# A change to a kernel

A Trainium2 kernel in raw Bass. Each change is traced through the code before it is run; then its result is given, and at the end why.

## The inputs

From the reference program:

~~~python
D_MODEL = 1024
BATCH = 1
SEQ = 128
DEPTH = 1
DEC_BATCH = 1
DEC_SEQ = 1024
PAST_LEN = 256
GRID_W = 64
MIX_WIDTH = D_MODEL
HG_WIDTH = MIX_WIDTH // 2
HG_HEAD_DIM = 128
HG_HEADS = HG_WIDTH // HG_HEAD_DIM
ATT_WIDTH = MIX_WIDTH - HG_WIDTH
HEAD_DIM = 64
N_HEADS = ATT_WIDTH // HEAD_DIM
N_KV_HEADS = 2
KV_WIDTH = N_KV_HEADS * HEAD_DIM
IN_WIDTH = 5 * HG_WIDTH + ATT_WIDTH + 2 * KV_WIDTH
D_FF = 128 * ((8 * D_MODEL // 3 + 127) // 128)
CHUNK = 16
Q_BLOCK = 128
ROPE_THETA = 10000.0
N_MOD = 9
ALPHA = (2.0 * DEPTH) ** 0.25
BETA = (8.0 * DEPTH) ** -0.25
LN_EPS = 1e-6
RMS_EPS = 1e-6
f32 = jnp.float32
kernel_name = "hymba_hgrn2_gqa_macaron_deepnorm_prefix_dit_step"
_drawn_inputs = setup_inputs
def setup_inputs(seed: int = 0) -> dict:
    key = jax.random.key(seed)
    ks = jax.random.split(key, 24)
    nrm = lambda k, shape, scale: scale * jax.random.normal(k, shape, f32)
    d = D_MODEL
    col_scale = jnp.ones((IN_WIDTH,), f32)
    col_scale = col_scale.at[HG_WIDTH:2 * HG_WIDTH].set(BETA).at[IN_WIDTH - KV_WIDTH:].set(BETA)
    return {
        "x_prompt": nrm(ks[0], (BATCH, SEQ, d), 1.0),
        "x_sample": nrm(ks[1], (DEC_BATCH, DEC_SEQ, d), 1.0),
        "cache_k": nrm(ks[2], (DEC_BATCH, DEPTH, PAST_LEN, N_KV_HEADS, HEAD_DIM), 1.0),
        "cache_v": nrm(ks[3], (DEC_BATCH, DEPTH, PAST_LEN, N_KV_HEADS, HEAD_DIM), 0.5),
        "state_hgrn_fwd": nrm(ks[4], (DEC_BATCH, DEPTH, HG_HEADS, HG_HEAD_DIM, HG_HEAD_DIM), 0.5),
        "state_hgrn_bwd": nrm(ks[5], (DEC_BATCH, DEPTH, HG_HEADS, HG_HEAD_DIM, HG_HEAD_DIM), 0.5),
        "c": nrm(ks[6], (DEC_BATCH, d), 1.0),
        "c_ctx": nrm(ks[7], (d,), 1.0),
        "w_mod": nrm(ks[8], (DEPTH, d, N_MOD * d), 0.5 * d ** -0.5),
        "b_mod": nrm(ks[9], (DEPTH, N_MOD * d), 0.02),
        "w_ffn1_in": nrm(ks[10], (DEPTH, d, 2 * D_FF), BETA * d ** -0.5),
        "w_ffn1_out": nrm(ks[11], (DEPTH, D_FF, d), BETA * D_FF ** -0.5),
        "w_ffn2_in": nrm(ks[12], (DEPTH, d, 2 * D_FF), BETA * d ** -0.5),
        "w_ffn2_out": nrm(ks[13], (DEPTH, D_FF, d), BETA * D_FF ** -0.5),
        "w_in": nrm(ks[14], (DEPTH, d, IN_WIDTH), d ** -0.5) * col_scale,
        "w_out": nrm(ks[15], (DEPTH, MIX_WIDTH, d), BETA * MIX_WIDTH ** -0.5),
        "q_norm_g": 1.0 + nrm(ks[16], (DEPTH, HEAD_DIM), 0.05),
        "k_norm_g": 1.0 + nrm(ks[17], (DEPTH, HEAD_DIM), 0.05),
        "hg_norm_g": 1.0 + nrm(ks[18], (DEPTH, HG_WIDTH), 0.05),
        "lb_logits_fwd": nrm(ks[19], (DEPTH + 1, HG_WIDTH), 0.5),
        "lb_logits_bwd": nrm(ks[20], (DEPTH + 1, HG_WIDTH), 0.5),
        "ln_g": 1.0 + nrm(ks[21], (DEPTH, 3, d), 0.05),
        "ln_b": nrm(ks[22], (DEPTH, 3, d), 0.02),
    }
def setup_inputs(seed=0):
    import zlib
    import numpy as np
    out = dict(_drawn_inputs(seed))
    spreads = {}
    factors = {'cache_k': 8.0,
     'cache_v': 8.0,
     'state_hgrn_fwd': 8.0,
     'state_hgrn_bwd': 8.0,
     'w_ffn1_in': 3.286,
     'w_ffn1_out': 3.288,
     'w_ffn2_in': 3.384,
     'w_ffn2_out': 3.376,
     'q_norm_g': 8.0,
     'hg_norm_g': 8.0}
    for name, (base, spread) in spreads.items():
        noise = np.random.default_rng([zlib.crc32(name.encode()), seed]).standard_normal(out[name].shape)
        drawn = base * np.exp(spread * noise) if base else spread * noise
        out[name] = __import__('jax').numpy.asarray(drawn.astype(out[name].dtype))
    for name, factor in factors.items():
        out[name] = (out[name] * factor).astype(out[name].dtype)
    return out
~~~

## The kernel

This version passes the check below. Parts that the changes do not touch are left out, as marked.

~~~python
from contextlib import ExitStack
import numpy as np
import concourse.bass as bass
from concourse import mybir
ALU = mybir.AluOpType
ACT = mybir.ActivationFunctionType
F32 = mybir.dt.float32
F16 = mybir.dt.float16
F32R = mybir.dt.float32r
I32 = mybir.dt.int32
AX_X = mybir.AxisListType.X
P = 128
D = 1024
KT = D // P
N_LAT, N_CTX = 1024, 128
TOK = N_LAT + N_CTX
NT = TOK // P
CTX_T = N_LAT // P
CH = 384
NCH = TOK // CH
# ... lines 21 to 23 left out
GB = 2
NG = NB // GB
HGW = 512
HGH = 4
NH, NKV, DH = 8, 2, 64
# ... lines 29 to 35 left out
EXPONENT = 0x7F800000
FULL = 2.0 ** -14
TINY = 1e-30
SCAN = 32
NSC = TOK // SCAN
LSC = N_LAT // SCAN
C_BMOD, C_LNG, C_LNB, C_C, C_CCTX, C_LBF, C_LBB, C_HGN, C_END = 0, 72, 96, 120, 128, 136, 144, 152, 156
# ... lines 43 to 49 stand in the diff
    def __call__(self, name, shape, dt=F32):
        size = int(np.prod(shape[1:])) * (2 if dt == F16 else 4)
        t = self.nc.alloc_sbuf_tensor_at(name, shape, dt, offset=self.at)
        self.at += (size + 31) // 32 * 32
        assert self.at <= self.nc.sbuf_usable_end, (name, self.at, self.nc.sbuf_usable_end)
        return t
class Chain:
    def __init__(self, eng, sem):
        self.eng, self.sem, self.n = eng, sem, 0
# ... lines 59 to 62 left out
class LoopChain(Chain):
    def begin(self, i, per, before=0):
# ... lines 65 to 69 left out
    def end(self):
# ... lines 71 to 77 left out
def largest(nc, out, x):
    return nc.vector.tensor_reduce(out, x, AX_X, ALU.max, apply_absolute_value=True)
class Feed:
    def __init__(self, K, ctx, nc, tag, src, tmp, banks, scale_i, shift_i, chunks=((0, 3), (3, 6), (6, 9))):
        self.K, self.nc, self.src, self.tmp, self.banks = K, nc, src, tmp, banks
        self.scale_i, self.shift_i, self.chunks = scale_i, shift_i, chunks
        sem = lambda n: K.semaphore(f"{tag}_{n}")
        self.turned, self.affine, self.hi, self.lo = sem("turned"), sem("affine"), sem("feed_hi"), sem("feed_lo")
# ... lines 86 to 98 left out
    def scale_pieces(self, act, c, *pieces):
        K, nc, nb = self.K, self.nc, len(self.banks)
        a0, wide = self.chunks[c][0] * P, (self.chunks[c][1] - self.chunks[c][0]) * P
        cuts = [(0, wide, 0)] if self.chunks[c][1] < NT else [(0, wide - P, 0), (wide - P, wide, 1)]
        for k in pieces:
# ... lines 104 to 107 left out
            for a, b, v in cuts:
                last = nc.scalar.activation(self.tmp[n % 2][:, a:b], self.banks[n % nb][:, a:b], ACT.Identity,
                                            bias=K.mod[:, self.shift_i * KT + k, v:v + 1],
                                            scale=K.mod[:, self.scale_i * KT + k, v:v + 1])
# ... lines 112 to 114 left out
    def scale(self, act, chunks=None):
# ... lines 116 to 118 left out
        K, nc = self.K, self.nc
# ... lines 120 to 127 left out
class Modulation:
# ... lines 129 to 132 left out
    def __init__(self, K, nc, place, banks):
        self.K, self.nc = K, nc
        sem = lambda n: K.semaphore(f"mod_{n}")
        self.rows1, self.rows2 = place("param_rows_1", [P, P]), place("param_rows_2", [C_END - P, P])
        self.silu = place("silu_cond", [P, KT, 2])
        self.pick = place("row_pick", [P, 2, 4, 4])
        self.row = place("gate_row", [4, 512])
        self.ncol = place("mod_scratch", [P, 16, 2])
        self.bounds = place("mod_bounds", [P, 8])
        self.ring_at = place.at
        self.ring = [place(f"w_mod_{i}", [P, 2, D]) for i in range(4)]
        self.acc = place("mod_sums", [P, 2, D])
        self.base = place("mod_row_base", [P, D])
        tmp = [place(f"mod_tmp_{i}", [P, CH]) for i in range(2)]
        self.feed = Feed(K, None, nc, "mod", K.Y, tmp, banks[4:7], 1, 0)
        self.p_col, self.p_mod, self.p_spread = banks[0], banks[1], banks[2]
        self.p_late, self.p_row, self.p_bound = banks[7][:, 3 * P:3 * P + 64], banks[6], banks[7][:, 3 * P:4 * P]
        self.rows_in, self.ident_ok, self.cols_t, self.cols_ok, self.silu_ok = (
            sem(n) for n in ("rows_in", "ident_ok", "cols_turned", "cols_ok", "silu_ok"))
        self.w_in = [sem(f"w_in_{i}") for i in range(4)]
        self.w_used, self.chain, self.mod_ok, self.x_in = (sem(n) for n in ("w_used", "chain", "mod_ok", "x_in"))
        self.bound_ok, self.bound_spread = sem("bounds_ready"), sem("bounds_spread")
        self.base_zero, self.base_in, self.picked, self.stepped = (
            sem(n) for n in ("row_base_zeroed", "row_base_loaded", "row_pick", "stepped"))
        self.summed, self.row_copied, self.row_out, self.late_read, self.late_ok = (
            sem(n) for n in ("summed", "row_copied", "rows_stored", "late_columns_read", "late_scaled"))
        self.w_mod = K.w_mod[0].rearrange("(k p) n -> p k n", p=P)
    def load_parameters(self, sp):
        K, rows1, rows2 = self.K, self.rows1, self.rows2
# ... lines 162 to 178 left out
    def load_late(self, sp, n):
        m, k = self.ORDER[n // 4], 2 * (n % 4)
        if n < 4:
            sp.wait_ge(self.w_used, n + 5)
        else:
            sp.wait_ge(self.stepped, 4 * (n - 3))
        sp.dma_start(self.ring[n % 4][:], self.w_mod[:, k:k + 2, m * D:(m + 1) * D]).then_inc(self.w_in[n % 4], 16)
# ... lines 186 to 199 left out
        nc, K = self.nc, self.K
        link = Chain(gp, self.picked)
# ... lines 202 to 211 left out
        nc, K = self.nc, self.K
# ... lines 213 to 253 left out
        K = self.K
# ... lines 255 to 267 left out
        nc, K = self.nc, self.K
        self.link = link = Chain(dve, self.chain)
# ... lines 270 to 278 left out
        nc, K, link, bounds = self.nc, self.K, self.link, self.bounds
# ... lines 280 to 314 left out
        nc, K, M, link, bounds, ncol = self.nc, self.K, self.K.mod, self.link, self.bounds, self.ncol
# ... lines 316 to 341 left out
        nc, K, link, bounds = self.nc, self.K, self.link, self.bounds
# ... lines 343 to 349 left out
class Projections:
    CHUNKS = ((0, 1), (1, 3), (3, 6), (6, 9))
    W, NP, NH10 = 256, 3, NH + NKV
    def __init__(self, K, nc, place, banks, ring_at, odd_at, out_at):
        self.K, self.nc = K, nc
        W, NP, NH10 = self.W, self.NP, self.NH10
        sem = lambda n: K.semaphore(f"qkv_{n}")
        fixed = lambda name, shape, at, dt=F32: nc.alloc_sbuf_tensor_at(name, shape, dt, offset=at)
        self.raw = [fixed(f"qkv_w_raw_{m}", [P, KT, W], ring_at + 8192 * m) for m in range(NP)]
# ... lines 359 to 361 left out
        self.part = [fixed(f"ffn1_gated_{i}", [P, D], out_at + 4096 * i) for i in range(2)]
# ... lines 363 to 366 left out
        self.gate = place("ffn1_gate_rows", [P, 2, D])
        self.rmax, self.wmax, self.wq, self.ws, self.winv = (
            place(f"qkv_w_{n}", [P, NP]) for n in ("row_max", "max", "unit", "scale", "inverse"))
        self.st, self.mv, self.rs = place("ffn1_stats", [P, 2, 6]), place("ffn1_meanvar", [P, NT, 2]), place("ffn1_rstd", [P, NT])
        self.ss, self.half = place("qkv_square_sums", [P, NT, NH10]), place("minus_half", [P, NH10])
        tmp = [fixed(f"qkv_feed_{i}", [P, CH], ring_at + 8192 + 1536 * i) for i in range(2)]
        self.feed = Feed(K, None, nc, "qkv", K.Y, tmp, banks[0:3], 4, 3, self.CHUNKS)
        self.banks, self.p_spread = [banks[3], banks[7]], banks[6]
        self.raw_in, self.w_max, self.w_spread, self.w_scale, self.w_hi, self.w_lo = (
            sem(n) for n in ("w_loaded", "w_max", "w_max_spread", "w_scaled", "w_hi", "w_lo"))
        self.gates, self.res, self.res_used = sem("gates_loaded"), [sem("residual_even"), sem("residual_odd")], sem("residual_used")
# ... lines 378 to 384 left out
        wv = self.K.w_mix[0].rearrange("(k p) n -> p k n", p=P)
# ... lines 386 to 400 left out
        K = self.K
# ... lines 402 to 419 left out
        nc, K, feed, W = self.nc, self.K, self.feed, self.W
# ... lines 421 to 478 left out
        nc, K, W, feed = self.nc, self.K, self.W, self.feed
# ... lines 480 to 522 left out
        nc, link = self.nc, self.link
# ... lines 524 to 533 left out
        self.link = Chain(dve, self.chain)
# ... lines 535 to 541 left out
    def vector(self, dve, py, hq, y_ready, y_added, done):
        nc, K, Y, feed, link, NH10 = self.nc, self.K, self.K.Y, self.feed, self.link, self.NH10
# ... lines 544 to 558 left out
        def unit(t):
            dve.wait_ge(self.bn, t + 1)
            dve.wait_ge(self.rstd, t + 1)
            nc.vector.tensor_scalar(Y[:, t, :], Y[:, t, :], self.mv[:, t, 0:1], self.rs[:, t:t + 1],
                                    ALU.subtract, ALU.mult).then_inc(self.z, 1)
# ... lines 564 to 566 left out
        def turned(t):
# ... lines 568 to 575 left out
            A, B = self.ra[:].rearrange("p (h d) -> p h d", d=DH), self.rb[:].rearrange("p (h c s e) -> p h c s e", h=NH10, c=2, s=2)
# ... lines 577 to 637 left out
    def pool(self, gp):
        nc = self.nc
        link = Chain(gp, self.pchain)
        link(nc.gpsimd.memset(self.half[:], -0.5))
        def norm_root(t):
            gp.wait_ge(self.bn, t + 1)
            link(nc.gpsimd.tensor_scalar(self.rs[:, t:t + 1], self.mv[:, t, 1:2], EPS, None, ALU.add))
            nc.gpsimd.tensor_tensor(self.rs[:, t:t + 1], self.rs[:, t:t + 1], self.half[:, 0:1], ALU.pow).then_inc(self.rstd, 1)
        def qk_root(t):
            gp.wait_ge(self.summed, t + 1)
            link(nc.gpsimd.tensor_scalar(self.ss[:, t, :], self.ss[:, t, :], 1.0 / DH, EPS, ALU.mult, ALU.add))
            nc.gpsimd.tensor_tensor(self.ss[:, t, :], self.ss[:, t, :], self.half[:], ALU.pow).then_inc(self.qk_rstd, 1)
# ... lines 650 to 654 left out
        norm_root(6)
        norm_root(7)
        norm_root(8)
# ... lines 658 to 683 stand in the diff
            sem(n) for n in ("w_hi", "w_lo", "o_hi", "o_lo", "y_ready", "y_taken"))
# ... lines 685 to 697 stand in the diff
        sp.dma_start(self.bB[:], K.ln_b[1:2, :].broadcast_to([P, D])).then_inc(self.affine_rows, 16)
    def load_residual(self, sp, t):
        if t >= 2:
            sp.wait_ge(self.res_used, t - 1)
        sp.dma_start(self.xs[t % 2][:], self.K.x1_rows(t)).then_inc(self.res[t % 2], 16)
# ... lines 703 to 721 stand in the diff
            for k in pieces:
# ... lines 723 to 731 stand in the diff
            unit(t, 1)
            if c == 0:
                win_spread(1)
            turn(c, 0, 1)
            unit(t + 1, 0)
# ... lines 737 to 742 left out
        pe.wait_ge(main.affine, 2 * KT)
# ... lines 744 to 746 left out
        self.feeds[1].turn_piece(pe, 0, k)
    def wait_columns(self, pe, c):
        pe.wait_ge(self.feeds[c // 2].lo, KT * (c % 2 + 1))
# ... lines 750 to 786 stand in the diff
        dve.wait_ge(self.rows, 64)
        dve.wait_ge(self.affine_rows, 32)
        for rows in (self.gR, self.bR, self.gB, self.bB):
            link(nc.vector.tensor_scalar(rows[:], rows[:], ALPHA, None, ALU.mult))
        dve.wait_ge(self.o_lo, KT)
    def residual(self, dve, t):
# ... lines 793 to 795 left out
        dve.wait_ge(self.res[t % 2], 16 * (t // 2 + 1))
        self.link(nc.vector.tensor_tensor(xs[:], xs[:], self.gR[:], ALU.mult))
        self.link(nc.vector.tensor_tensor(xs[:], xs[:], self.bR[:], ALU.add))
    def gated(self, dve, t, *halves):
        for half in halves:
            u, cols = 2 * t + half, slice(half * 512, (half + 1) * 512)
            dve.wait_ge(self.y_ready, u + 1)
            self.nc.vector.scalar_tensor_tensor(self.K.Y[:, t, cols], self.py[u % 3], self.oq[:], self.gate[:, int(t == CTX_T), cols],
                                                ALU.mult, ALU.mult).then_inc(self.y_taken, 1)
    def sums(self, dve, t):
        nc, Y = self.nc, self.K.Y
        dve.wait_ge(self.y_taken, 2 * t + 2)
        nc.vector.tensor_tensor(Y[:, t, :], Y[:, t, :], self.xs[t % 2][:], ALU.add).then_inc(self.res_used, 1)
# ... lines 809 to 811 left out
        for half in range(2):
            self.link(nc.vector.bn_stats(self.st[:, half, :], Y[:, t, half * 512:(half + 1) * 512]))
        nc.vector.bn_aggr(self.mv[:, t, :], self.st[:]).then_inc(self.bn, 1)
    def unit(self, dve, t):
        Y = self.K.Y
        dve.wait_ge(self.bn, t + 1)
        dve.wait_ge(self.rstd, t + 1)
        self.nc.vector.tensor_scalar(Y[:, t, :], Y[:, t, :], self.mv[:, t, 0:1], self.rs[:, t:t + 1],
                                     ALU.subtract, ALU.mult).then_inc(self.z, 1)
    def affine(self, dve, *tiles):
        Y = self.K.Y
        for t in tiles:
            dve.wait_ge(self.feeds[t // 6].turned, KT if t // TPC != 1 else 2 * KT)
            dve.wait_ge(self.z, t + 1)
            self.link(self.nc.vector.tensor_tensor(Y[:, t, :], Y[:, t, :], self.gB[:], ALU.mult))
            self.link(self.nc.vector.tensor_tensor(Y[:, t, :], Y[:, t, :], self.bB[:], ALU.add))
# ... lines 828 to 865 left out
    def pool(self, gp):
        nc, link = self.nc, Chain(gp, self.pchain)
        link(nc.gpsimd.memset(self.half[:], -0.5))
        for t in range(NT):
            gp.wait_ge(self.bn, t + 1)
            link(nc.gpsimd.tensor_scalar(self.rs[:, t:t + 1], self.mv[:, t, 1:2], EPS, None, ALU.add))
            nc.gpsimd.tensor_tensor(self.rs[:, t:t + 1], self.rs[:, t:t + 1], self.half[:], ALU.pow).then_inc(self.rstd, 1)
# ... lines 873 to 879 stand in the diff
        self.gB, self.bB = place(f"{tag}_ln_g_rows", [P, D]), place(f"{tag}_ln_b_rows", [P, D])
        self.st, self.mv, self.rs = place(f"{tag}_stats", [P, 2, 6]), place(f"{tag}_meanvar", [P, NT, 2]), place(f"{tag}_rstd", [P, NT])
        self.half = place(f"{tag}_minus_half", [P, 1])
        self.top, self.all, self.q, self.s = (place(f"{tag}_chunk_{n}", [P, NCH]) for n in ("top", "all_max", "unit", "scale"))
        self.fac, self.row = place(f"{tag}_chunk_factor", [P, NCH, GB]), place(f"{tag}_chunk_row_max", [P, GB])
        self.gates, self.rows, self.chain, self.pchain = (
            sem(n) for n in ("gates_loaded", "rows_loaded", "end_chain", "end_pool_chain"))
        self.bn, self.rstd, self.centred, self.row_done, self.stored = (
            sem(n) for n in ("bn_done", "rstd_done", "centred", "rows_done", "rows_stored"))
    def load_gates(self, sp):
        for v in range(2):
            sp.dma_start(self.gate[:, v, :], self.K.mod_rows[v:v + 1, self.gate_i * D:(self.gate_i + 1) * D]
                         .broadcast_to([P, D])).then_inc(self.gates, 16)
    def load_rows(self, sp):
        K = self.K
        sp.dma_start(self.gB[:], K.ln_g[self.ln_i:self.ln_i + 1, :].broadcast_to([P, D])).then_inc(self.rows, 16)
        sp.dma_start(self.bB[:], K.ln_b[self.ln_i:self.ln_i + 1, :].broadcast_to([P, D])).then_inc(self.rows, 16)
# ... lines 897 to 903 left out
        link = Chain(gp, self.pchain)
# ... lines 905 to 910 left out
        self.link = Chain(dve, self.chain)
        dve.wait_ge(self.rows, 32)
    def tile(self, dve, t, py, y_ready, y_added, done):
        nc, Y, link, c = self.nc, self.K.Y, self.link, t // TPC
        for half in range(2):
            m, cols = 2 * t + half, slice(half * 512, (half + 1) * 512)
# ... lines 917 to 921 left out
        for half in range(2):
# ... lines 923 to 932 left out
def ffn_phase(nc, K, place, banks, tag, w_in, w_out, unit_i, first=False, out_dst=None):
    with ExitStack() as ctx:
        sem = lambda n: K.semaphore(f"{tag}_{n}")
# ... lines 936 to 938 left out
        GV, wout_at = 1 if first else 2, place.at
# ... lines 940 to 943 left out
        odd_at = place.at - 4 * GB * TOK
        h = [place(f"{tag}_h_{x}", [P, GB, TOK], F16) for x in ("hi", "lo")]
        sa = [place(f"{tag}_silu_{i}", [P, CH]) for i in range(2)]
        rmax, wmax, wq, ws, winv = (place(f"{tag}_win_{n}", [P, 2]) for n in ("row_max", "max", "unit", "scale", "inverse"))
        omax, oq, os_ = (place(f"{tag}_wout_{n}", [P, GB]) for n in ("max", "unit", "scale"))
        hmax = place(f"{tag}_h_max", [P, GB, NCH])
        hrow = place(f"{tag}_h_row_max", [P, GB])
        htop, hall, hq, hs = (place(f"{tag}_h_{n}", [P, 1]) for n in ("top", "all_max", "unit", "scale"))
        hfac = place(f"{tag}_h_factor", [P, GB])
        mod = qkv = end = mix = None
        if first:
            mod = Modulation(K, nc, place, banks)
            place.at = max(place.at, mod.ring_at + 49152)
# ... lines 957 to 963 stand in the diff
        w_max, w_spread, w_scale, in_hi, in_lo = (sem(n) for n in ("win_max", "win_max_spread", "win_scaled", "win_hi", "win_lo"))
        out_in = [sem("wout_loaded_even"), sem("wout_loaded_odd")]
        o_scale, out_hi, out_lo = sem("wout_scaled"), sem("wout_hi"), sem("wout_lo")
        au, silu, hprod, h_hi, h_lo = sem("au_ready"), sem("silu_done"), sem("h_done"), sem("h_hi"), sem("h_lo")
        h_max, h_spread, h_scale = sem("h_max"), sem("h_max_spread"), sem("h_scaled")
        y_ready, y_added, chain = sem("y_ready"), sem("y_added"), sem("chain")
# ... lines 970 to 975 left out
        def _(sp):
            def load_in(blk, par):
                for s in range(2):
                    sp.dma_start(wraw[par][:, s], wi_v[:, s, :, bass.ds(blk * P, P)]).then_inc(raw_in[par], 16)
# ... lines 980 to 1021 left out
                mod.load_first(sp)
            else:
                mix.load(sp)
# ... lines 1025 to 1032 stand in the diff
                for b in range(GB):
                    load_out(b, b)
            sp.wait_ge(in_lo, 1)
            load_in(2, 0)
            if mix:
                for t in range(6, NT):
                    mix.load_residual(sp, t)
                sp.wait_ge(mix.y_ready, 2 * NT)
# ... lines 1041 to 1066 left out
        def _(pe):
# ... lines 1068 to 1164 left out
            def first_group(i):
# ... lines 1166 to 1187 left out
                if i == 9:
                    pe.wait_ge(y_added, (i - 1) * HPG + 3)
                    qkv.spread(pe)
                    bank_free = lambda: pe.wait_ge(qkv.w_scale, 1)
# ... lines 1192 to 1194 left out
            if mod:
                mod.first_products(pe, spread_first)
                mod.first_spread(pe)
                opening_group()
                for i in range(1, NG):
# ... lines 1200 to 1209 stand in the diff
                    group(i)
                last_group(NG - 1)
            if mod:
# ... lines 1213 to 1216 left out
        def _(act):
            def win_hi(blk, par):
                act.wait_ge(w_scale, blk + 1)
                nc.scalar.activation(win[par][0][:], wraw[par][:], ACT.Copy, scale=ws[:, par:par + 1]).then_inc(in_hi, 1)
            def wout_hi(i):
                act.wait_ge(o_scale, i + 1)
                for b in range(GB):
                    nc.scalar.activation(wout[0][:, b], oraw[b][:].unsqueeze(1) if mod else end.gated[:, b], ACT.Copy,
                                         scale=os_[:, b:b + 1]).then_inc(out_hi, 1)
            def hidden_hi(i, par):
                act.wait_ge(h_scale, i + 1)
                for c in range(NCH):
                    for b in range(GB):
                        nc.scalar.activation(h[0][:, b, c * CH:(c + 1) * CH], hf[par][:, b, c * CH:(c + 1) * CH], ACT.Copy,
                                             scale=hfac[:, b:b + 1]).then_inc(h_hi, 1)
            def gate(i, b, c, n=None):
                s = (b * NCH + c if n is None else n) % 2
                u = i * UPG + (b * NCH + c if n is None else n)
                act.wait_ge(au, u + 1)
                act.wait_ge(hprod, u + 1)
                nc.scalar.activation(sa[s][:], pa[s][:, 0:CH], ACT.Silu, scale=winv[:, b:b + 1]).then_inc(silu, 1)
# ... lines 1238 to 1253 left out
            def chunk_hi(c):
                act.wait_ge(h_scale, NG + c)
                for b in range(GB):
                    nc.scalar.activation(h[0][:, b, c * CH:(c + 1) * CH], hf[0][:, b, c * CH:(c + 1) * CH], ACT.Copy,
                                         scale=end.fac[:, c, b:b + 1]).then_inc(h_hi, 1)
# ... lines 1259 to 1291 left out
            else:
                main, late = mix.feeds
                mix.splits_hi(act)
                win_hi(0, 0)
                main.scale_pieces(act, 0, 0, 1, 2, 3)
                win_hi(1, 1)
                main.scale_pieces(act, 0, 4, 5, 6, 7)
                main.scale(act, (1,))
                gate(0, 0, 0, n=0)
# ... lines 1301 to 1310 stand in the diff
                    group(i, 0)
                    group(i + 1, 1)
                last_group(NG - 1)
# ... lines 1314 to 1317 left out
        def _(dve):
# ... lines 1319 to 1321 left out
            def win_max(blk, par, n):
                dve.wait_ge(raw_in[par], n * 32 + 32)
                largest(nc, rmax[:, par:par + 1], wraw[par][:].rearrange("p s k n -> p (s k n)")).then_inc(w_max, 1)
# ... lines 1325 to 1328 left out
            def win_scale(blk, par):
                win_power(blk, par)
                nc.vector.tensor_tensor(winv[:, par:par + 1], wq[:, par:par + 1], K.unit_a[:, unit_i:unit_i + 1],
                                        ALU.mult).then_inc(w_scale, 1)
# ... lines 1333 to 1337 left out
            def wout_scale(i):
                for b in range(GB):
                    dve.wait_ge(out_in[b], i * 16 + 16)
                    if mod:
                        link(largest(nc, omax[:, b:b + 1], oraw[b][:]))
                    else:
                        link(nc.vector.tensor_tensor(end.gated[:, b], oraw[b][:].unsqueeze(1).broadcast_to([P, 2, D]), end.gate[:], ALU.mult))
                        link(largest(nc, omax[:, b:b + 1], end.gated[:, b].rearrange("p v n -> p (v n)")))
                link(nc.vector.tensor_scalar(oq[:].bitcast(I32), omax[:].bitcast(I32), EXPONENT, None, ALU.bitwise_and))
                link(nc.vector.tensor_scalar(oq[:], oq[:], TINY, FULL, ALU.max, ALU.mult))
                nc.vector.reciprocal(os_[:], oq[:]).then_inc(o_scale, 1)
            def wout_lo(i):
                dve.wait_ge(o_scale, i + 1)
                for b in range(GB):
                    dve.wait_ge(out_hi, i * GB + (b + 1))
                    nc.vector.scalar_tensor_tensor(wout[1][:, b], oraw[b][:].unsqueeze(1) if mod else end.gated[:, b], os_[:, b:b + 1],
                                                   wout[0][:, b], ALU.mult, ALU.subtract).then_inc(out_lo, 1)
            def product(i, par, b, c, n=None):
                s = (b * NCH + c if n is None else n) % 2
                u = i * UPG + (b * NCH + c if n is None else n)
                dst = hf[par][:, b, c * CH:(c + 1) * CH]
                dve.wait_ge(silu, u + 1)
                nc.vector.scalar_tensor_tensor(dst, pu[s][:, 0:CH], winv[:, b:b + 1], sa[s][:],
                                               ALU.mult, ALU.mult).then_inc(hprod, 1)
                dve.wait_ge(hprod, u + 3)
                link(largest(nc, hmax[:, b, c:c + 1], dst))
# ... lines 1364 to 1375 left out
            def hidden_lo(i, par):
                for c in range(NCH):
                    for b in range(GB):
                        at = slice(c * CH, (c + 1) * CH)
# ... lines 1380 to 1542 left out
            else:
# ... lines 1544 to 1546 left out
                dve.wait_ge(end.gates, 32)
                mix.affine(dve, 1)
                product(0, 0, 0, 0, n=0)
                late.rest_pieces(dve, 0, 0, 1, 2, 3, 4, 5)
                product(0, 0, 1, 0, n=1)
                late.rest_pieces(dve, 0, 6, 7)
# ... lines 1553 to 1566 stand in the diff
                link.at = link.n
                per = 26
                link.begin(1, per, link.at - per)
                group(1, 1, 1, rows=True)
                link.end()
# ... lines 1572 to 1592 left out
def attention_phase(nc, K, place, banks):
    HPK = NH // NKV
    with ExitStack() as ctx:
        sem = lambda n: K.semaphore(f"att_{n}")
# ... lines 1597 to 1600 left out
        NU = NT * NKV
# ... lines 1602 to 1617 left out
        cache_in, q_twice, v_hi, v_lo, turned, hi, lo, rows = (
# ... lines 1619 to 1629 left out
        tiles = [len(keys(u)) for u in range(NU)]
# ... lines 1631 to 1639 left out
        split_at = {x: sum(y[0] != "r" for y in order[:i + 1]) for i, x in enumerate(order)}
# ... lines 1641 to 1965 left out
def hgrn_phase(nc, K, place, banks):
    with ExitStack() as ctx:
        sem = lambda n: K.semaphore(f"scan_{n}")
        raw, rmax = K.scan_raw, K.scan_rmax
        W = [[place(f"scan_w_{s}_{x}", [P, KT, P], F16) for x in ("hi", "lo")] for s in range(4)]
        wmax, wq = place("scan_w_max", [P, 5]), place("scan_w_unit", [P, 5])
        ws, winv = ([place(f"scan_w_{n}_{i}", [P, 5]) for i in range(2)] for n in ("scale", "inverse"))
# ... lines 1973 to 1977 left out
        B = [[place(f"scan_buf_{d}_{i}", [P, TOK]) for i in range(4)] for d in range(2)]
        nb = place("scan_norm", [P, TOK])
        S = place("states", [P, NSC, P])
# ... lines 1981 to 1992 left out
        (raw_in, w_hi, w_lo, acc_p, left, lbs, ready, head) = (
            sem(n) for n in ("w_loaded", "w_hi", "w_lo", "projected", "left_psum", "lb_ready", "consts_ready", "head_cols"))
        (logf, sums, sums_e, dev, e_dev, factors) = (
            sem(n) for n in ("logf", "sums", "sums_exp", "deviation", "deviation_exp", "factors"))
        (kt_s, kb_s, vb_s, a_s, am_s, u_s, st_s, o_s, oe_s) = (
# ... lines 1998 to 2003 stand in the diff
        V_, G_, F0, Q_, F1 = range(5)
        NBLK = 5
        COLS = SCAN_COLS
        COUNT = [NT, NCH, NCH, NCH, NCH]
# ... lines 2008 to 2018 left out
        ring_at = {x: i for i, x in enumerate(ring)}
        split_at = [(0, V_), (0, G_), (0, F0), (0, Q_), (0, F1), (1, V_), (1, F0), (1, Q_)]
        for n in range(1, HGH):
            split_at += [(n, G_), (n, F1)] + ([(n + 1, V_), (n + 1, F0), (n + 1, Q_)] if n + 1 < HGH else [])
        split_at = {x: i for i, x in enumerate(split_at)}
# ... lines 2024 to 2037 left out
        def _(sp):
# ... lines 2039 to 2045 left out
            def load(n, b):
                sp.wait_ge(w_lo, split_at[n - 1, b] + 1)
                sp.dma_start(raw[:, b], wv[:, :, COLS[b] + n * P:COLS[b] + (n + 1) * P]).then_inc(raw_in, 16)
            def spread_max(n, late):
                done = 2 * (n - 1) + late
                a, b = (4, 5) if late else (0, 4)
                sp.wait_ge(w_max, done + 1)
# ... lines 2053 to 2059 left out
            load(1, V_)
            load(1, G_)
            load(1, F0)
            load(1, Q_)
# ... lines 2064 to 2070 stand in the diff
                    load(h + 2, Q_)
                    load(h + 2, G_)
                    spread_max(h + 2, 0)
                    load(h + 2, F1)
# ... lines 2075 to 2080 left out
            sp.wait_ge(stored, HGH * 32 + 32)
        @block.gpsimd
        def _(gp):
# ... lines 2084 to 2101 left out
            for h in range(HGH):
# ... lines 2103 to 2105 left out
                for t0, t1 in ((0, 4), (4, NT)):
                    for c in range(CPT):
                        rows = slice(c * SCAN, (c + 1) * SCAN)
# ... lines 2109 to 2360 left out
        def _(dve):
# ... lines 2362 to 2397 left out
            def gates(h, d):
# ... lines 2399 to 2411 left out
                mid, end = (SCAN // 2 - 1, SCAN - 1) if d == 0 else (SCAN // 2, 0)
# ... lines 2413 to 2416 left out
            def products(h, d):
                if h >= HGH:
                    return
                Bk, Bq, Bi, Bd = B[d]
                dve.wait_ge(sums_e, h * 2 + d + 1)
                dve.wait_ge(e_dev, h * 2 + d + 1)
                dve.wait_ge(left, ring_at[h, Q_, NCH - 1] + 4)
                bc = lambda i: sc[d][:, i, :].unsqueeze(2).broadcast_to([P, NSC, SCAN])
                nc.vector.tensor_tensor(Bq[:], q[:], Bq[:], ALU.mult)
                link(nc.vector.tensor_tensor(Bd[:], Bk[:], Bd[:], ALU.mult))
                nc.vector.tensor_tensor(view_chunks(Bi), view_chunks(Bq), bc(0), ALU.mult)
                nc.vector.tensor_tensor(view_chunks(Bk), view_chunks(Bd), bc(2), ALU.mult).then_inc(factors, 1)
            def take_out(h, d, r):
                tiles = rounds[d][r]
# ... lines 2431 to 2460 left out
            def norm(h):
                if h < 0:
                    return
# ... lines 2464 to 2469 stand in the diff
                split(n, G_)
                dve.wait_ge(stored, h * 32 + 32)
                dve.wait_ge(init_in, h * 32 + 32)
                states(h, 0, 0, 0, 1)
                gates(h, 1)
                states(h, 0, 0, 2, 3)
                masked(h, 0, 1)
# ... lines 2477 to 2482 stand in the diff
                masked(h, 0, 2)
                take_out(h, 0, 1)
                states(h, 0, 2, 0)
                dve.sem_inc(fin_s, 1)
                last = row_max(n + 1, 0, G_, Q_)
                if last is not None:
# ... lines 2489 to 2511 stand in the diff
                if last is not None:
                    last.then_inc(w_max, 1)
                split(n + 1, Q_)
            dve.wait_ge(w_turned, 1)
            power(0, 0, NBLK, first_max.rearrange("p (j q) -> p j q", q=P))
# ... lines 2517 to 2523 left out
            row_max(1, 0, V_, G_, F0, Q_).then_inc(w_max, 1)
            split(0, F1)
            row_max(1, 1, F1).then_inc(w_max, 1)
# ... lines 2527 to 2535 left out
def rope_tables(np):
    half = DH // 2
# ... lines 2538 to 2553 left out
def program(nc, K):
    K.nc, K.held = nc, []
    place = Plan(nc, (nc.sbuf_base + 63) // 64 * 64)
    K.ident = place("ident", [P, P])
    K.mod = place("mod_cols", [P, 72, 2])
    K.cols = place("param_cols", [P, C_END])
    K.lbd = place("lb_logit_difference", [P, 2, HGH])
    K.unit_a = place("act_units", [P, 8])
    K.A = [place("act_hi", [P, KT, TOK], F16), place("act_lo", [P, KT, TOK], F16)]
    K.o_at = place.at
    K.Y = place("Y", [P, NT, D])
    phase = place.at
    mix = Plan(nc, K.o_at)
    K.O = mix("mix_out_T", [P, KT, TOK])
    mix_at = mix.at
    K.QK = mix("qk_rows", [P, NT, QW + KVW])
    K.V = mix("v_rows", [P, NT, KVW])
# ... lines 2571 to 2576 stand in the diff
        K.wide = [psum[:, 1024 * i:1024 * (i + 1)] for i in range(4)]
        banks = [psum[:, 512 * i:512 * (i + 1)] for i in range(8)]
        K.mod_rows = nc.dram_tensor("mod_rows", (2, N_MOD * D), F32).ap()
        K.spread = nc.dram_tensor("partition_maxima", (8, P), F32).ap()
        x1 = nc.dram_tensor("x_after_1", (TOK, D), F32).ap()
        K.x_rows = lambda t: K.x_sample[0, t * P:(t + 1) * P, :] if t < CTX_T else K.x_prompt[0]
        K.x1_rows = lambda t: x1[t * P:(t + 1) * P, :]
# ... lines 2584 to 2602 left out
    K, arrays = Kernel(), {}
    def declare(attr, array):
        arrays["in_" + attr] = np.ascontiguousarray(array)
        K.__dict__[attr] = nc.dram_tensor("in_" + attr, arrays["in_" + attr].shape, F32, kind="ExternalInput").ap()
# ... lines 2607 to 2610 left out
        K.__dict__[name] = nc.dram_tensor("out_" + name, shape, F32, kind="ExternalOutput").ap()
    K.ln_g, K.ln_b = K.ln_g[0], K.ln_b[0]
    K.cache_k, K.cache_v = K.cache_k[0, 0], K.cache_v[0, 0]
    K.state_f, K.state_b = K.state_f[0, 0], K.state_b[0, 0]
    K.new_f, K.new_b = K.new_f[0, 0], K.new_b[0, 0]
    K.new_k = K.new_k[0, 0].rearrange("t h d -> t (h d)")
    K.new_v = K.new_v[0, 0].rearrange("t h d -> t (h d)")
# ... lines 2618 to 2620 left out
~~~

## The check

Each version is built for the chip and then run in the instruction-level simulator with its race detector on. The run must end, and the outputs must be finite and agree with the reference within bounds. A version can fail by a data race, a semaphore race, a deadlock, NaN or inf, wrong values, a read of memory that it has not written, or a refusal by the build. The simulator fills memory that was never written with NaN and refuses most reads of bytes that still belong to an earlier tile.

## Change 1, to the kernel above

~~~diff
--- before.py
+++ after.py
@@ -43,7 +43,7 @@
 PASSES = ((0, 0), (0, 1), (1, 0))
 SCAN_RAW_AT = 208864
 SCAN_COLS = (HGW, 4 * HGW, 2 * HGW, 0, 3 * HGW)
-CHUNK_ORDER = ((0, 0), (1, 0), (0, 1), (1, 1), (0, 2), (1, 2))
+OPEN_ORDER = ((0, 0), (1, 0), (0, 1), (0, 2), (1, 1), (1, 2))
 class Plan:
     def __init__(self, nc, base):
         self.nc, self.at = nc, base
@@ -658,26 +658,26 @@
         for t in range(2, NT):
             qk_root(t)
 class MixOut:
-    def __init__(self, K, nc, place, banks, raw_at, w_at, row_at, feed_at):
+    def __init__(self, K, nc, place, banks, w_at, row_at, feed_at):
         self.K, self.nc = K, nc
         sem = lambda n: K.semaphore(f"mixout_{n}")
         fixed = lambda name, shape, at, dt=F32: nc.alloc_sbuf_tensor_at(f"mixout_{name}", shape, dt, offset=at)
-        self.raw = fixed("w_raw", [P, KT, D], raw_at)
+        self.raw, self.wmax, self.omax = K.mix_raw, K.mix_wmax, K.mix_omax
         self.w = [fixed(f"w_{x}", [P, KT, D], w_at + 16384 * i, F16) for i, x in enumerate(("hi", "lo"))]
         self.gR, self.bR = fixed("residual_ln_g", [P, D], row_at), fixed("residual_ln_b", [P, D], row_at + 4096)
         tmp = [fixed(f"feed_{i}", [P, CH], feed_at + 1536 * i) for i in range(4)]
         self.gate = place("mixout_gate_rows", [P, 2, D])
         self.gB, self.bB = place("mixout_ln_g_rows", [P, D]), place("mixout_ln_b_rows", [P, D])
         self.xs = [place(f"mixout_residual_{i}", [P, D]) for i in range(2)]
-        self.wmax, self.wq, self.ws, self.omax, self.ofac = (place(f"mixout_{n}", [P, KT]) for n in ("w_max", "w_unit", "w_scale", "o_max", "o_factor"))
+        self.wq, self.ws, self.otops, self.ofac = (place(f"mixout_{n}", [P, KT]) for n in ("w_unit", "w_scale", "o_weighted_max", "o_factor"))
         self.otop, self.oall, self.oq, self.os = (place(f"mixout_o_{n}", [P, 1]) for n in ("top", "all_max", "unit", "scale"))
         self.st, self.mv, self.rs = place("mixout_stats", [P, 2, 6]), place("mixout_meanvar", [P, NT, 2]), place("mixout_rstd", [P, NT])
         self.half = place("mixout_minus_half", [P, 1])
         self.feeds = [Feed(K, None, nc, "mixout", K.Y, tmp[0:2], banks[0:4], 7, 6, ((0, 3), (3, 6))),
                       Feed(K, None, nc, "mixout_end", K.Y, tmp[2:4], banks[4:7], 7, 6, ((6, 9),))]
         self.py, self.o_spread_to = banks[4:7], banks[0][:, 0:P]
-        self.raw_in, self.rows, self.affine_rows, self.res, self.res_used = (
-            [sem(f"w_loaded_{i}") for i in range(4)], sem("rows_loaded"), sem("ln_rows_loaded"), [sem("residual_even"), sem("residual_odd")], sem("residual_used"))
+        self.rows, self.affine_rows, self.res, self.res_used = (
+            sem("rows_loaded"), sem("ln_rows_loaded"), [sem("residual_even"), sem("residual_odd")], sem("residual_used"))
         self.o_max, self.o_spread, self.o_scale, self.w_scale, self.chain, self.pchain = (
             sem(n) for n in ("o_max", "o_max_spread", "o_scaled", "w_scaled", "chain", "pool_chain"))
         self.w_hi, self.w_lo, self.o_hi, self.o_lo, self.y_ready, self.y_taken = (
@@ -685,13 +685,13 @@
         self.bn, self.rstd, self.z = sem("bn_done"), sem("rstd_done"), sem("z_done")
     def load(self, sp):
         K = self.K
-        wv = K.w_mix_out[0].rearrange("(k p) n -> p k n", p=P)
-        for k in range(0, KT, 2):
-            sp.dma_start(self.raw[:, k:k + 2, :], wv[:, k:k + 2, :]).then_inc(self.raw_in[k // 2], 16)
         for v in range(2):
             sp.dma_start(self.gate[:, v, :], K.mod_rows[v:v + 1, 5 * D:6 * D].broadcast_to([P, D])).then_inc(self.rows, 16)
         sp.dma_start(self.gR[:], K.ln_g[0:1, :].broadcast_to([P, D])).then_inc(self.rows, 16)
         sp.dma_start(self.bR[:], K.ln_b[0:1, :].broadcast_to([P, D])).then_inc(self.rows, 16)
+    def load_late(self, sp):
+        K = self.K
+        sp.wait_ge(self.w_lo, KT)
         for t in range(2):
             self.load_residual(sp, t)
         sp.dma_start(self.gB[:], K.ln_g[1:2, :].broadcast_to([P, D])).then_inc(self.affine_rows, 16)
@@ -703,19 +703,15 @@
     def tensor(self, pe, win_spread):
         nc, K = self.nc, self.K
         main = self.feeds[0]
+        def products(t, half, k):
+            for n, (a, w) in enumerate(PASSES):
+                last = nc.tensor.matmul(self.py[(2 * t + half) % 3], K.A[a][:, k, t * P:(t + 1) * P], self.w[w][:, k, half * 512:(half + 1) * 512],
+                                        start=(k == 0 and n == 0), stop=(k == KT - 1 and n == 2))
+            return last
         def unit(t, half):
-            u = 2 * t + half
-            if u >= 3:
-                pe.wait_ge(self.y_taken, u - 2)
-            n = 0
+            pe.wait_ge(self.y_taken, 2 * t + half - 2)
             for k in range(KT):
-                if u == 0:
-                    pe.wait_ge(self.w_lo, k + 1)
-                    pe.wait_ge(self.o_lo, k + 1)
-                for a, w in PASSES:
-                    last = nc.tensor.matmul(self.py[u % 3], K.A[a][:, k, t * P:(t + 1) * P], self.w[w][:, k, half * 512:(half + 1) * 512],
-                                            start=(n == 0), stop=(n == 3 * KT - 1))
-                    n += 1
+                last = products(t, half, k)
             last.then_inc(self.y_ready, 1)
         def turn(c, *pieces):
             pe.wait_ge(self.z, TPC * (c + 1))
@@ -723,9 +719,15 @@
                 main.turn_piece(pe, c, k)
         pe.wait_ge(self.o_max, 1)
         spread_max(nc, K, self.o_spread_to, self.otop[:]).then_inc(self.o_spread, 1)
-        for t in range(3):
-            unit(t, 0)
-            unit(t, 1)
+        for k in range(KT):
+            pe.wait_ge(self.w_lo, k + 1)
+            pe.wait_ge(self.o_lo, k + 1)
+            for t, half in ((0, 0), (0, 1), (1, 0)):
+                last = products(t, half, k)
+                if k == KT - 1:
+                    last.then_inc(self.y_ready, 1)
+        for t, half in ((1, 1), (2, 0), (2, 1)):
+            unit(t, half)
         win_spread(0)
         for c, t in ((0, 3), (1, 6)):
             unit(t, 0)
@@ -750,37 +752,33 @@
     def splits_hi(self, act):
         nc, K = self.nc, self.K
         act.wait_ge(self.w_scale, 1)
-        for k in range(KT):
-            nc.scalar.activation(self.w[0][:, k, :], self.raw[:, k, :], ACT.Copy, scale=self.ws[:, k:k + 1]).then_inc(self.w_hi, 1)
-        act.wait_ge(self.o_scale, 1)
-        for k in range(KT):
-            nc.scalar.activation(K.A[0][:, k, :], K.O[:, k, :], ACT.Copy, scale=self.ofac[:, k:k + 1]).then_inc(self.o_hi, 1)
+        for k in range(KT + 1):
+            if k < KT:
+                nc.scalar.activation(self.w[0][:, k, :], self.raw[k][:], ACT.Copy, scale=self.ws[:, k:k + 1]).then_inc(self.w_hi, 1)
+            if k == 1:
+                act.wait_ge(self.o_scale, 1)
+            if k:
+                nc.scalar.activation(K.A[0][:, k - 1, :], K.O[:, k - 1, :], ACT.Copy, scale=self.ofac[:, k - 1:k]).then_inc(self.o_hi, 1)
     def splits(self, dve):
         nc, K, link = self.nc, self.K, Chain(dve, self.chain)
         self.link = link
-        link(largest(nc, self.omax[:], K.O[:]))
-        for k in range(0, KT, 2):
-            dve.wait_ge(self.raw_in[k // 2], 16)
-            link(largest(nc, self.wmax[:, k:k + 2], self.raw[:, k:k + 2, :]))
-        link(nc.vector.tensor_scalar(self.wq[:].bitcast(I32), self.wmax[:].bitcast(I32), EXPONENT, None, ALU.bitwise_and))
+        link(nc.vector.tensor_scalar(self.wq[:].bitcast(I32), self.wmax.bitcast(I32), EXPONENT, None, ALU.bitwise_and))
         link(nc.vector.tensor_scalar(self.wq[:], self.wq[:], TINY, FULL, ALU.max, ALU.mult))
+        link(nc.vector.tensor_tensor(self.otops[:], self.omax, self.wq[:], ALU.mult))
+        nc.vector.tensor_reduce(self.otop[:], self.otops[:], AX_X, ALU.max).then_inc(self.o_max, 1)
         nc.vector.reciprocal(self.ws[:], self.wq[:]).then_inc(self.w_scale, 1)
-        link(nc.vector.tensor_tensor(self.omax[:], self.omax[:], self.wq[:], ALU.mult))
-        nc.vector.tensor_reduce(self.otop[:], self.omax[:], AX_X, ALU.max).then_inc(self.o_max, 1)
         def w_rest(k):
             dve.wait_ge(self.w_hi, k + 1)
-            nc.vector.scalar_tensor_tensor(self.w[1][:, k, :], self.raw[:, k, :], self.ws[:, k:k + 1], self.w[0][:, k, :],
+            nc.vector.scalar_tensor_tensor(self.w[1][:, k, :], self.raw[k][:], self.ws[:, k:k + 1], self.w[0][:, k, :],
                                            ALU.mult, ALU.subtract).then_inc(self.w_lo, 1)
-        for k in range(KT // 2):
-            w_rest(k)
         dve.wait_ge(self.o_spread, 1)
         link(nc.vector.tensor_reduce(self.oall[:], self.o_spread_to, AX_X, ALU.max))
         power_of_two(nc, link, self.oall[:], self.oq[:], self.os[:])
         nc.vector.tensor_scalar(self.ofac[:], self.wq[:], self.os[:], None, ALU.mult).then_inc(self.o_scale, 1)
-        for k in range(KT // 2, KT):
-            w_rest(k)
+        dve.wait_ge(self.w_scale, 1)
         dve.wait_ge(self.o_scale, 1)
         for k in range(KT):
+            w_rest(k)
             dve.wait_ge(self.o_hi, k + 1)
             nc.vector.scalar_tensor_tensor(K.A[1][:, k, :], K.O[:, k, :], self.ofac[:, k:k + 1], K.A[0][:, k, :],
                                            ALU.mult, ALU.subtract).then_inc(self.o_lo, 1)
@@ -873,7 +871,6 @@
 class Ending:
     def __init__(self, K, nc, tag, place, ln_i, gate_i, out_dst):
         self.K, self.nc, self.ln_i, self.gate_i, self.out_dst = K, nc, ln_i, gate_i, out_dst
-        self.at = place.at
         sem = lambda n: K.semaphore(f"{tag}_{n}")
         self.gate = place(f"{tag}_gate_rows", [P, 2, D])
         self.gated = place(f"{tag}_wout_gated", [P, GB, 2, D])
@@ -957,7 +954,7 @@
             qkv = Projections(K, nc, place, banks, mod.ring_at, odd_at, out_at)
         else:
             end = Ending(K, nc, tag, place, 2, 8, out_dst)
-            mix = MixOut(K, nc, place, banks, end.at, wout_at, odd_at, odd_at + 4 * GB * TOK)
+            mix = MixOut(K, nc, place, banks, wout_at, odd_at, odd_at + 4 * GB * TOK)
         pa, pu, py = banks[0:2], banks[2:4], banks[4:7]
         h_all, w_all = banks[7][:, 0:P], [banks[7][:, P:2 * P], banks[7][:, 2 * P:3 * P]]
         raw_in = [sem("win_loaded_even"), sem("win_loaded_odd")]
@@ -1025,8 +1022,8 @@
                 load_in(0, 0)
             load_in(1, 1)
             if mix:
-                sp.wait_ge(mix.w_lo, KT)
                 end.load_gates(sp)
+                mix.load_late(sp)
                 for t in range(2, 6):
                     mix.load_residual(sp, t)
             else:
@@ -1200,10 +1197,10 @@
                     first_group(i)
             else:
                 mix.tensor(pe, lambda blk: spread_win(1, 1) if blk else spread_first())
-                for n, (b, c) in enumerate(CHUNK_ORDER):
+                for n, (b, c) in enumerate(OPEN_ORDER):
                     mix.wait_columns(pe, c)
                     up(0, b, c, (lambda k: mix.turn_last(pe, k)) if n == 1 else None, n=n)
-                    if n == 4:
+                    if n == 3:
                         pe.wait_ge(w_scale, 2)
                         spread_win(2, 0)
                 with pe.Fori(1, NG - 1, 1) as i:
@@ -1301,10 +1298,10 @@
                 late.scale(act)
                 gate(0, 1, 0, n=1)
                 gate(0, 0, 1, n=2)
+                gate(0, 0, 2, n=3)
+                win_hi(2, 0)
+                gate(0, 1, 1, n=4)
                 wout_hi(0)
-                gate(0, 1, 1, n=3)
-                gate(0, 0, 2, n=4)
-                win_hi(2, 0)
                 gate(0, 1, 2, n=5)
                 group(1, 1)
                 with act.Fori(2, NG - 1, 2) as i:
@@ -1553,14 +1550,14 @@
                 win_max(2, 0, 1)
                 mix.affine(dve, 2)
                 product(0, 0, 0, 1, n=2)
-                wout_scale(0)
-                product(0, 0, 1, 1, n=3)
-                wout_lo(0)
-                mix.affine(dve, 3)
-                product(0, 0, 0, 2, n=4)
+                mix.affine(dve, 3, 4)
+                product(0, 0, 0, 2, n=3)
                 win_scale(2, 0)
                 win_lo(2, 0)
-                mix.affine(dve, 4, 5)
+                wout_scale(0)
+                product(0, 0, 1, 1, n=4)
+                wout_lo(0)
+                mix.affine(dve, 5)
                 product(0, 0, 1, 2, n=5)
                 hidden_max(0)
                 win_max(3, 1, 1)
@@ -1998,6 +1995,7 @@
             sem(n) for n in ("ke_turned", "ke_copied", "v_blocks", "weights", "weights_masked", "updates", "states", "out", "out_taken"))
         init_in, fin_s, sq_s, rs_s = (sem(n) for n in ("init_loaded", "final_ready", "squares", "rstd"))
         stored, chain, pchain = sem("states_stored"), sem("chain"), sem("pool_chain")
+        mix_in = [sem("mixout_w_loaded_first"), sem("mixout_w_loaded_last")]
         first_max, w_turned = K.wide[3][:, 0:5 * P], sem("first_w_max_spread")
         w_max, w_stored, w_spread, w_scale = sem("w_max"), sem("w_max_stored"), sem("w_max_loaded"), sem("w_scaled")
         wv = K.w_mix[0].rearrange("(k p) n -> p k n", p=P)
@@ -2064,7 +2062,17 @@
             spread_max(1, 0)
             load(1, F1)
             spread_max(1, 1)
+            def mix_weights(k, part):
+                sp.dma_start(K.mix_raw[k][:], K.w_mix_out[0][k * P:(k + 1) * P, :]).then_inc(mix_in[part], 16)
             for h in range(HGH):
+                if h == HGH - 2:
+                    for b in (V_, F0, Q_, G_, F1):
+                        sp.wait_ge(w_lo, split_at[HGH - 1, b] + 1)
+                        mix_weights(b, 0)
+                if h == HGH - 1:
+                    sp.wait_ge(acc_p, ring_at[HGH - 1, F1, NCH - 1] + 1)
+                    for k in range(NBLK, KT):
+                        mix_weights(k, 1)
                 if h + 2 < HGH:
                     load(h + 2, V_)
                     load(h + 2, F0)
@@ -2464,6 +2472,16 @@
                 dve.wait_ge(rs_s, h + 1)
                 link(nc.vector.scalar_tensor_tensor(acc[:], acc[:], K.cols[:, C_HGN + h:C_HGN + h + 1], nb[:], ALU.mult, ALU.mult))
                 link(nc.vector.tensor_tensor(K.O[:, h, :], acc[:], K.O[:, h, :], ALU.mult))
+                out_max(h)
+            def out_max(*tiles):
+                for k in tiles:
+                    largest(nc, K.mix_omax[:, k:k + 1], K.O[:, k, :])
+            def mix_weight_max(h, *tiles):
+                if h < HGH - 1:
+                    return
+                for k in tiles:
+                    dve.wait_ge(mix_in[k // NBLK], 16 * (KT - NBLK if k >= NBLK else NBLK))
+                    largest(nc, K.mix_wmax[:, k:k + 1], K.mix_raw[k][:])
             def scan_head(h):
                 n = h + 1
                 masked(h, 0, 0)
@@ -2477,6 +2495,7 @@
                 norm(h - 1)
                 take_out(h, 0, 0)
                 row_max(n + 1, 0, V_, F0)
+                mix_weight_max(h, 0, 1)
                 states(h, 0, 1, 0, 1)
                 products(h, 1)
                 states(h, 0, 1, 2, 3)
@@ -2489,23 +2508,30 @@
                     last.then_inc(w_max, 1)
                 take_out(h, 0, 2)
                 masked(h, 1, 0)
+                if h in (1, 2):
+                    out_max(2 * h + 2, 2 * h + 3)
+                mix_weight_max(h, 2, 3)
                 weight_scale(n, 1)
                 states(h, 1, 0, 0, 1)
                 split(n, F1)
+                mix_weight_max(h, 4)
                 states(h, 1, 0, 2, 3)
                 masked(h, 1, 1)
                 take_out(h, 1, 0)
                 columns(n)
                 weight_scale(n + 1, 0)
                 split(n + 1, V_)
+                mix_weight_max(h, 5)
                 states(h, 1, 1, 0, 1)
                 gates(n, 0)
+                mix_weight_max(h, 6)
                 states(h, 1, 1, 2, 3)
                 masked(h, 1, 2)
                 take_out(h, 1, 1)
                 states(h, 1, 2, 0)
                 dve.sem_inc(fin_s, 1)
                 products(n, 0)
+                mix_weight_max(h, 7)
                 split(n + 1, F0)
                 take_out(h, 1, 2)
                 last = row_max(n + 1, 1, F1)
@@ -2571,6 +2597,9 @@
     att_at = mix.at
     K.scan_raw = nc.alloc_sbuf_tensor_at("scan_w_raw", [P, 5, KT, P], F32, offset=SCAN_RAW_AT)
     K.scan_rmax = K.unit_a[:, 3:8]
+    K.mix_raw = [nc.alloc_sbuf_tensor_at(f"mixout_w_raw_{k}", [P, D], F32, offset=SCAN_RAW_AT + 4096 * k if k < 5 else mix_at + 4096 * (k - 5))
+                 for k in range(KT)]
+    K.mix_omax, K.mix_wmax = K.cols[:, C_BMOD:C_BMOD + KT], K.cols[:, C_BMOD + KT:C_BMOD + 2 * KT]
     with ExitStack() as ctx:
         psum = ctx.enter_context(nc.psum_tensor("psum", [P, 4096], F32))
         K.score_banks = psum[:, 0:2560]
~~~

### Trace

1. Inventory of the hunks.
- `OPEN_ORDER` replaces `CHUNK_ORDER`.
- `MixOut` loses its own raw tile, `raw_in`, `wmax` and `omax`, and gains `otops`.
- `load` loses the weight DMAs. `load_late` waits `w_lo >= KT`, then loads the residuals and `gB`/`bB`.
- `tensor` interleaves three PSUM groups per k. `splits_hi` and `splits` interleave the w and O splits.
- `Ending.at` goes. `end.load_gates` moves ahead of the `w_lo` wait.
- The ffn2 opening is reordered on PE, ACT and DVE.
- The scan gains `mix_in`, eight weight DMAs, `out_max` and `mix_weight_max`.
- `program` adds `K.mix_raw`, plus `mix_omax` and `mix_wmax` in `K.cols[:, 0:16]`.

2. `OPEN_ORDER`: PE order is (0,0),(1,0),(0,1),(0,2),(1,1),(1,2). ACT gates run n=0..5 as (0,0),(1,0),(0,1),(0,2),(1,1),(1,2), and the DVE products match. For n=3, chunk 2 needs tiles 6 to 8, whose feed is `late`, scaled before n=1 on ACT. `spread_win(2, 0)` after n=3 precedes `win_scale(2, 0)` after product n=3. `wout_scale(0)` precedes product n=4, while ACT issues `gate` n=4 and then `wout_hi(0)`. DVE product 4 needs only that gate, and `wout_lo(0)` follows it. No cycle.

3. PE products: `for t, half in ((0, 0), (0, 1), (1, 0))` gives indices 0, 1, 2, so banks 4, 5, 6. Each bank has one group with `start` at k=0, n=0. The Trainium skill's PSUM page clears bits per bank, so the three groups do not disturb each other. At k=7 `y_ready` goes 1, 2, 3. `unit(1, 1)` has u=3 and waits `y_taken >= 1` before reusing bank 4; unit (2,1) waits 3. Closed.

4. The split handshake: ACT writes w hi 0 and w hi 1, waits `o_scale`, then writes O hi 0. DVE sends `o_max`, waits `o_spread`, sends `o_scale`, then `w_rest(0)` waits `w_hi >= 1` and the O rest waits `o_hi >= 1`. At k=7, ACT does w hi 7, O hi 6, then (k=8) O hi 7. No engine waits backward. `ws` is covered by `dve.wait_ge(self.w_scale, 1)`.

5. `mix_in`: part 0 receives V_, F0, Q_, G_, F1, which are indices 0, 2, 3, 1, 4, in total 80. The wait is `16 * NBLK` = 80. Part 1 receives k=5, 6, 7, in total 48, and the wait is 16*3 = 48. Both are full totals, so a partial increment from another transfer cannot satisfy them.

6. Scan deadlock? At h=2 SP waits for the w_lo of splits (3,V_),(3,F0),(3,Q_),(3,G_),(3,F1). DVE does the first three in head 1 and the last two in head 2, with `split(n, F1)` before `fin_s`. Head 2 needs `stored` and `init_in` of 96, which iteration 1's traffic supplies by the printed counts. `mix_weight_max(3, 0, 1)` needs iteration 2's DMAs. SP lines 2075-2080 are left out; nothing printed makes a cycle.

7. `mix_raw[0..4]` against `scan_raw`: each block is 8*128*4 = 4096 bytes, so `mix_raw[b]` covers exactly `raw[:, b]`, and the w_lo wait for that block follows its last printed read. `mix_raw[5..7]` takes 12288 bytes from `mix_at`. The `acc_p` wait names head 3's F1 projection, but the ring order is left out. Indices 0..15 of `K.cols` were b_mod columns; the printed scan reads `C_HGN`, columns 152 and up. `out_max` covers 0..3 through `norm`, 4,5 at h=1 and 6,7 at h=2. All eight are written.

8. Do the raw weights survive into ffn2? Their last readers are `splits_hi` (ACT) and `w_rest` (DVE) there, so the ffn2 plan must keep off 208864..229344 until `w_lo` is 8. Let base be S, `(nc.sbuf_base + 63) // 64 * 64`. Persistent tiles: ident 512, mod 576, cols 640, lbd 32, unit_a 32, A 36864, giving o_at = S+38656. Y adds 36864: phase = S+75520.

9. The ffn2 tiles, sized by their uses: wraw 2*8192 and win 4*4096 give S+108288 = wout_at. wout 16384, oraw 8192 and hf 18432 give S+151296. Check: `odd_at` is then wout_at+33792, and MixOut's 32768-byte w pair fits before it. h 9216, sa 3072 and small tiles 480 give S+164064. Ending: gate 8192, gated 16384, gB and bB 8192 make 32768, exactly the size of the old raw tile placed at `end.at`, which confirms the model. Small tiles of 448 give S+197280. The declarations at lines 936-943 are left out, but the uses require these sizes.

10. MixOut: gate ends at S+205472, gB/bB at S+213664, xs at S+221856. wq, ws, otops, ofac, the four o tiles, st, mv, rs and half take 512 bytes, ending at S+222368. The limit asserted by `Plan`, with SBUF at most 229376, keeps S at or below 7008. The small tiles therefore start between 221856 and 228864, always inside the raw range; with S near 0 they lie in `mix_raw[3]`, 221152..225248, and with larger S they reach `mix_raw[4]`.

11. Does a wait protect them? `sp.wait_ge(self.w_lo, KT)` in `load_late` holds back xs, gB and bB, DMA targets below the small tiles. DVE writes `self.wq[:]` as the first instruction of `splits`. Pool executes `link(nc.gpsimd.memset(self.half[:], -0.5))` at once, with nothing awaited. ACT later reads `self.raw[k][:]` over all 4096 bytes, and so does `w_rest`. ACT waits only for `w_scale`, which DVE increments, and no printed wait orders it after Pool's memset. `half` thus overlaps the raw weight read with no order, and wq/ws overwrite weights as well.

12. A second hazard: `mix_at` equals `phase`, the start of the ffn plan. If wraw is first there, `load_in(0, 0)` overwrites `mix_raw[5]` and `[6]` before their split. If win is first, its writer `win_hi(0, 0)` follows the split. That order is left out.

13. Ranking: the Pool memset of `half` against the ACT and DVE reads of a raw weight tile is unordered for every admissible base, if the size model holds, and arises at the opening of ffn2. Wrong values would follow from the overwritten weights, but the detector should report the race first. The residual doubt is the undisclosed allocation lines.

Verdict before the run: it fails with a data race (chance of passing: 20 in 100).

### Result

The version failed with a data race.

~~~text
RaceCondition: Single-core race (core 0)
READ(mixout_w_raw_3_64) without proper synchronization with prior op WRITE(mixout_minus_half_18636) which is Pool instruction #155, but this READ is only synchronized with Pool instructions through #154.
Prior Instruction I-22631 :  PL Memset out=[dt.float32@mixout_minus_half_18636_set:[[1, 128], [1, 1]]] mode=Const constant=3204448256  update:S[mixout_pool_chain]++1
Current Instruction I-20757 : ACT Activation out=[dt.float16@mixout_w_hi_18612_set+3072:[[8192, 128], [1, 1024]]] in=[dt.float32@mixout_w_raw_3_64_set:[[1024, 128], [1, 1024]], 0, dt.float32@mixout_w_scale_18626_set+3:[[8, 128], [1, 1]], 0] func=ActivationFunctionType.Copy  update:S[mixout_w_hi]++1
~~~

## Trying a fix

Step 11 found this: Pool's memset of mixout_minus_half (instruction #155) is unordered with ACT's read of mixout_w_raw_3, ordered only through #154. The small tiles, wq and ws included, need bytes below 208864; placing them before gate cures all, and DVE's overwriting too.

~~~diff
--- before.py
+++ after.py
@@ -667,11 +667,11 @@
         self.gR, self.bR = fixed("residual_ln_g", [P, D], row_at), fixed("residual_ln_b", [P, D], row_at + 4096)
         tmp = [fixed(f"feed_{i}", [P, CH], feed_at + 1536 * i) for i in range(4)]
-        self.gate = place("mixout_gate_rows", [P, 2, D])
-        self.gB, self.bB = place("mixout_ln_g_rows", [P, D]), place("mixout_ln_b_rows", [P, D])
-        self.xs = [place(f"mixout_residual_{i}", [P, D]) for i in range(2)]
         self.wq, self.ws, self.otops, self.ofac = (place(f"mixout_{n}", [P, KT]) for n in ("w_unit", "w_scale", "o_weighted_max", "o_factor"))
         self.otop, self.oall, self.oq, self.os = (place(f"mixout_o_{n}", [P, 1]) for n in ("top", "all_max", "unit", "scale"))
         self.st, self.mv, self.rs = place("mixout_stats", [P, 2, 6]), place("mixout_meanvar", [P, NT, 2]), place("mixout_rstd", [P, NT])
         self.half = place("mixout_minus_half", [P, 1])
+        self.gate = place("mixout_gate_rows", [P, 2, D])
+        self.gB, self.bB = place("mixout_ln_g_rows", [P, D]), place("mixout_ln_b_rows", [P, D])
+        self.xs = [place(f"mixout_residual_{i}", [P, D]) for i in range(2)]
         self.feeds = [Feed(K, None, nc, "mixout", K.Y, tmp[0:2], banks[0:4], 7, 6, ((0, 3), (3, 6))),
                       Feed(K, None, nc, "mixout_end", K.Y, tmp[2:4], banks[4:7], 7, 6, ((6, 9),))]
~~~

In the failing layout half, 25056 bytes past MixOut's start, lay below raw 3's end, 225248, so that start is at most 200160. The 512 moved bytes plus 8192 for gate then end at or below 208864. The later row tiles wait for w_lo; the total is unchanged. The remaining risk is step 12's: if wraw lies first in the left-out plan, load_in races with raw 5. Chance of passing: 72 in 100.

The patched version passed the check.

The run confirms that the patched version passes; it was not run on a chip. The patch cures the fault: it moves addresses only, adds no order and gives up no part of the change. No other printed place needs mending. "The small tiles, wq and ws included, need bytes below 208864" is too broad: `st`, `mv` and `rs` are first written after `y_ready`, hence after `w_lo` is complete. The forecast's doubt over raw 5 rested on left-out lines.

## Why change 1 failed

The rule is that a tile placed over a buffer still live from an earlier phase may be written only after the buffer's last read. The residual and affine rows keep it through `sp.wait_ge(self.w_lo, KT)`; Pool's constant and DVE's scale tiles had no such wait.

A chip would be harmed: by the code, the DVE-written `wq` and `ws` land on live weights whatever the timing, and `half` does so whenever Pool's memset comes before the last read of `raw[3]` (not run). In the kernel before the change the raw tile lay at `end.at`, over `Ending`'s 32768 bytes, apart from these tiles.

The trace in hindsight. The prediction of a data race was right. Steps 10 and 11 decided it, and their addresses recount: 197280 + 8192 + 8192 + 8192 = 221856, plus 512 gives 222368.

Step 11 says "ACT waits only for `w_scale`", but at k == 1 ACT also waits for `o_scale`, before `raw[3]`. DVE increments both, so the finding stands.

Step 6 puts `split(n, F1)` before `fin_s`, but `scan_head` raises `fin_s` twice for each head, and the split comes before only the second.

Steps 9 and 10 rested on sizes inferred from uses, as the declarations are left out; the message confirms the overlap with `mix_raw[3]`, which under those sizes puts S below 2912.

Step 12 left a doubt over `mix_raw[5]` and `mix_raw[6]` against `load_in(0, 0)`. The patched version keeps those addresses and passed, so the checker found no such fault there. The left-out SP and ring lines of steps 6 and 7 likewise caused no failure in that run.

To carry over. When a buffer moves to a fixed address and stays live into the next phase, add up that phase's placed tiles and check each one that falls in the range, small scratch and constant tiles included, for an order, by a wait or a chain of waits, from the buffer's last read to the tile's first write.
